# Gate logarithms and value-transpose staging in the HGRN part of the even mixer

A Trainium2 kernel in Tile, reviewed for correctness before it was run.

## The reference

~~~python
import math
import jax, jax.numpy as jnp
from jax import lax
import numpy as np
D_MODEL = 1024
BATCH = 1
SEQ = 256
DEPTH = 2
N_MIXERS = 2
N_META = 16
D_FF = 2816
CONV_WIDTH = 3
HEAD_DIM = 64
V_DIM = 2 * HEAD_DIM
N_HEADS = D_MODEL // (2 * HEAD_DIM)
ROT_DIM = HEAD_DIM // 4
ROPE_THETA = 500000.0
Q_BLOCK = 128
FRONT_PAD = Q_BLOCK - N_META
N_CONV_LAYERS = (DEPTH + N_MIXERS - 1) // N_MIXERS
N_ATTN_LAYERS = DEPTH // N_MIXERS
NORM_EPS = 1e-6
SUBLN_EPS = 1e-5
NEG_INF = -1e30
def rms_norm(t, g, eps=NORM_EPS):
    t32 = t.astype(jnp.float32)
    t32 = t32 * lax.rsqrt(jnp.mean(t32 * t32, axis=-1, keepdims=True) + eps)
    return t32.astype(t.dtype) * g.astype(t.dtype)
def swiglu(h, w_gu, w_down):
    g, u = jnp.split(h @ w_gu, 2, axis=-1)
    return (jax.nn.silu(g) * u) @ w_down
def short_conv_mixer(h, w_in, conv_w, w_out):
    b, c, xt = jnp.split(h @ w_in, 3, axis=-1)
    u = c * xt
    u = lax.conv_general_dilated(
        u, conv_w[:, None, :].astype(u.dtype),
        window_strides=(1,), padding=((CONV_WIDTH - 1, 0),),
        dimension_numbers=('NWC', 'WIO', 'NWC'),
        feature_group_count=u.shape[-1])
    return (b * u) @ w_out
def partial_rope(t, cos, sin):
    half = ROT_DIM // 2
    t1 = t[..., :half]
    t2 = t[..., half:ROT_DIM]
    c = cos[None, :, None, None, :]
    s = sin[None, :, None, None, :]
    return jnp.concatenate([t1 * c - t2 * s, t1 * s + t2 * c, t[..., ROT_DIM:]], axis=-1)
def diff_attention_mixer(h, w_qkv, lam_p, subln_g, w_o, lambda_init):
    bsz, seq_len, d = h.shape
    dt = h.dtype
    q, k, v = jnp.split(h @ w_qkv, 3, axis=-1)
    q = q.reshape(bsz, seq_len, N_HEADS, 2, HEAD_DIM)
    k = k.reshape(bsz, seq_len, N_HEADS, 2, HEAD_DIM)
    v = v.reshape(bsz, seq_len, N_HEADS, V_DIM)
    pos = jnp.arange(seq_len, dtype=jnp.float32)
    inv_freq = ROPE_THETA ** (-jnp.arange(0, ROT_DIM, 2, dtype=jnp.float32) / ROT_DIM)
    ang = pos[:, None] * inv_freq[None, :]
    cos = jnp.cos(ang).astype(dt)
    sin = jnp.sin(ang).astype(dt)
    q = partial_rope(q, cos, sin)
    k = partial_rope(k, cos, sin)
    q = jnp.pad(q, ((0, 0), (FRONT_PAD, 0), (0, 0), (0, 0), (0, 0))).transpose(0, 2, 3, 1, 4)
    k = jnp.pad(k, ((0, 0), (FRONT_PAD, 0), (0, 0), (0, 0), (0, 0))).transpose(0, 2, 3, 1, 4)
    v = jnp.pad(v, ((0, 0), (FRONT_PAD, 0), (0, 0), (0, 0))).transpose(0, 2, 1, 3)
    lp = seq_len + FRONT_PAD
    lam32 = lam_p.astype(jnp.float32)
    lam = (jnp.exp(jnp.sum(lam32[0] * lam32[1])) - jnp.exp(jnp.sum(lam32[2] * lam32[3]))
           + lambda_init)
    scale = HEAD_DIM ** -0.5
    outs = []
    for j in range(lp // Q_BLOCK):
        q0, q1 = j * Q_BLOCK, (j + 1) * Q_BLOCK
        qb = q[:, :, :, q0:q1]
        kb = k[:, :, :, :q1]
        vb = v[:, :, :q1]
        s = jnp.einsum('bhcqd,bhckd->bhcqk', qb, kb).astype(jnp.float32) * scale
        qi = jnp.arange(q0, q1)[:, None]
        ki = jnp.arange(q1)[None, :]
        mask = (ki <= qi) & (ki >= FRONT_PAD)
        p = jax.nn.softmax(jnp.where(mask, s, NEG_INF), axis=-1)
        a = p[:, :, 0] - lam * p[:, :, 1]
        outs.append(jnp.einsum('bhqk,bhkv->bhqv', a.astype(dt), vb))
    o = jnp.concatenate(outs, axis=2)[:, :, FRONT_PAD:]
    o = rms_norm(o, subln_g, SUBLN_EPS) * (1.0 - lambda_init)
    o = o.transpose(0, 2, 1, 3).reshape(bsz, seq_len, d)
    return o @ w_o
def first_inputs(seed: int = 0) -> dict:
    key = jax.random.key(seed)
    ks = jax.random.split(key, 20)
    def nrm(k, shape, scale):
        return jax.random.normal(k, shape, jnp.float32) * scale
    def gains(k, shape):
        return 1.0 + nrm(k, shape, 0.02)
    D = D_MODEL
    return {
        'x': nrm(ks[0], (BATCH, SEQ, D), 1.0),
        'meta_tokens': nrm(ks[1], (N_META, D), 1.0),
        'ln_ffn1': gains(ks[2], (DEPTH, 2, D)),
        'ffn1_w_gu': nrm(ks[3], (DEPTH, D, 2 * D_FF), D ** -0.5),
        'ffn1_w_down': nrm(ks[4], (DEPTH, D_FF, D), D_FF ** -0.5),
        'ln_mix': gains(ks[5], (DEPTH, 2, D)),
        'conv_w_in': nrm(ks[6], (N_CONV_LAYERS, D, 3 * D), D ** -0.5),
        'conv_w': nrm(ks[7], (N_CONV_LAYERS, CONV_WIDTH, D), CONV_WIDTH ** -0.5),
        'conv_w_out': nrm(ks[8], (N_CONV_LAYERS, D, D), D ** -0.5),
        'attn_w_qkv': nrm(ks[9], (N_ATTN_LAYERS, D, 3 * D), D ** -0.5),
        'attn_lambda': nrm(ks[10], (N_ATTN_LAYERS, 4, HEAD_DIM), 0.1),
        'attn_subln_g': gains(ks[11], (N_ATTN_LAYERS, V_DIM)),
        'attn_w_o': nrm(ks[12], (N_ATTN_LAYERS, D, D), D ** -0.5),
        'ln_ffn2': gains(ks[13], (DEPTH, 2, D)),
        'ffn2_w_gu': nrm(ks[14], (DEPTH, D, 2 * D_FF), D ** -0.5),
        'ffn2_w_down': nrm(ks[15], (DEPTH, D_FF, D), D_FF ** -0.5),
    }
def first_block(x, meta_tokens, ln_ffn1, ffn1_w_gu, ffn1_w_down, ln_mix,
              conv_w_in, conv_w, conv_w_out, attn_w_qkv, attn_lambda,
              attn_subln_g, attn_w_o, ln_ffn2, ffn2_w_gu, ffn2_w_down):
    bsz = x.shape[0]
    meta = jnp.broadcast_to(meta_tokens.astype(x.dtype)[None], (bsz, N_META, x.shape[-1]))
    h = jnp.concatenate([meta, x], axis=1)
    for i in range(DEPTH):
        f = swiglu(rms_norm(h, ln_ffn1[i, 0]), ffn1_w_gu[i], ffn1_w_down[i])
        h = h + 0.5 * rms_norm(f, ln_ffn1[i, 1])
        hn = rms_norm(h, ln_mix[i, 0])
        j = i // N_MIXERS
        if i % N_MIXERS == 0:
            m = short_conv_mixer(hn, conv_w_in[j], conv_w[j], conv_w_out[j])
        else:
            lambda_init = 0.8 - 0.6 * math.exp(-0.3 * i)
            m = diff_attention_mixer(hn, attn_w_qkv[j], attn_lambda[j],
                                     attn_subln_g[j], attn_w_o[j], lambda_init)
        h = h + rms_norm(m, ln_mix[i, 1])
        f = swiglu(rms_norm(h, ln_ffn2[i, 0]), ffn2_w_gu[i], ffn2_w_down[i])
        h = h + 0.5 * rms_norm(f, ln_ffn2[i, 1])
    return h[:, N_META:]
HGRN_HEADS = 4
HGRN_KEY = 128
HGRN_VAL = 128
HGRN_KW = HGRN_HEADS * HGRN_KEY
HGRN_VW = HGRN_HEADS * HGRN_VAL
HGRN_CHUNK = 64
POOL_WINDOWS = (2, 4, 8, 16)
POOL_GROUP = 128
POOL_WIDTH = POOL_GROUP * len(POOL_WINDOWS)
FOX_HEADS = 16
FOX_HEAD_DIM = 64
FOX_WIDTH = FOX_HEADS * FOX_HEAD_DIM
FOX_BLOCK = 128
EVEN_IN = 2 * HGRN_KW + 2 * HGRN_VW + 2 * POOL_WIDTH
EVEN_MIX = HGRN_VW + POOL_WIDTH
ODD_IN = 4 * FOX_WIDTH + FOX_HEADS
N_EVEN = (DEPTH + 1) // 2
N_ODD = DEPTH // 2
EPS = 1e-6
def rms_norm_2(x, g):
    xf = x.astype(jnp.float32)
    y = xf * lax.rsqrt(jnp.mean(xf * xf, axis=-1, keepdims=True) + EPS)
    return (y * g.astype(jnp.float32)).astype(x.dtype)
def hgrn2_chunked(q, k, v, logf):
    b_, s_, h_, kd = q.shape
    vd = v.shape[-1]
    nc = s_ // HGRN_CHUNK
    def to_chunks(t):
        return t.reshape(b_, nc, HGRN_CHUNK, h_, t.shape[-1]).transpose(1, 0, 3, 2, 4)
    causal = jnp.tril(jnp.ones((HGRN_CHUNK, HGRN_CHUNK), dtype=bool))
    def step(state, inp):
        qc, kc, vc, gc = inp
        cum = jnp.cumsum(gc, axis=2)
        diff = cum[:, :, :, None, :] - cum[:, :, None, :, :]
        decay = jnp.where(causal[:, :, None], jnp.exp(jnp.minimum(diff, 0.0)), 0.0)
        scores = jnp.einsum('bhtk,bhsk,bhtsk->bhts', qc, kc, decay)
        out = (jnp.einsum('bhts,bhsv->bhtv', scores, vc)
               + jnp.einsum('bhtk,bhkv->bhtv', qc * jnp.exp(cum), state))
        last = cum[:, :, -1:, :]
        state = (jnp.exp(last[:, :, 0, :])[..., None] * state
                 + jnp.einsum('bhsk,bhsv->bhkv', kc * jnp.exp(last - cum), vc))
        return state, out
    s0 = jnp.zeros((b_, h_, kd, vd), jnp.float32)
    _, out = lax.scan(step, s0, (to_chunks(q), to_chunks(k), to_chunks(v), to_chunks(logf)))
    return out.transpose(1, 0, 3, 2, 4).reshape(b_, s_, h_, vd)
def multiscale_pool(u):
    b_, s_, _ = u.shape
    groups = u.reshape(b_, s_, len(POOL_WINDOWS), POOL_GROUP)
    csum = jnp.cumsum(groups, axis=1)
    csum = jnp.concatenate([jnp.zeros_like(csum[:, :1]), csum], axis=1)
    pos = jnp.arange(s_)
    outs = []
    for gi, w in enumerate(POOL_WINDOWS):
        cg = csum[:, :, gi]
        lagged = jnp.concatenate([jnp.zeros((b_, w - 1, POOL_GROUP), cg.dtype), cg[:, :s_ - w + 1]], axis=1)
        count = jnp.minimum(pos + 1, w).astype(cg.dtype)[None, :, None]
        outs.append((cg[:, 1:] - lagged) / count - groups[:, :, gi])
    return jnp.stack(outs, axis=2)
def even_mixer(h, w_in, lower, onorm_g, pool_w, pool_scale, w_out):
    b_, s_, _ = h.shape
    proj = (h @ w_in).astype(jnp.float32)
    cuts = [HGRN_KW, 2 * HGRN_KW, 2 * HGRN_KW + HGRN_VW, 2 * HGRN_KW + 2 * HGRN_VW,
            2 * HGRN_KW + 2 * HGRN_VW + POOL_WIDTH]
    q, f, i, g_a, u, g_b = jnp.split(proj, cuts, axis=-1)
    lb = lower.astype(jnp.float32)
    forget = lb + (1.0 - lb) * jax.nn.sigmoid(f)
    logf = jnp.log(forget)
    key = 1.0 - forget
    kh = lambda t: t.reshape(b_, s_, HGRN_HEADS, HGRN_KEY)
    o_a = hgrn2_chunked(kh(q), kh(key), i.reshape(b_, s_, HGRN_HEADS, HGRN_VAL), kh(logf))
    o_a = rms_norm_2(o_a, onorm_g.reshape(HGRN_HEADS, HGRN_VAL)).reshape(b_, s_, HGRN_VW) * jax.nn.silu(g_a)
    pooled = multiscale_pool(u)
    o_b = jnp.einsum('bsgc,gcd->bsgd', pooled, pool_w.astype(jnp.float32)).reshape(b_, s_, POOL_WIDTH)
    o_b = o_b * pool_scale.astype(jnp.float32) * jax.nn.silu(g_b)
    mixed = jnp.concatenate([o_a, o_b], axis=-1).astype(h.dtype)
    return mixed @ w_out
def odd_mixer(h, w_in, b_f, qnorm_g, knorm_g, w_out):
    b_, s_, _ = h.shape
    proj = (h @ w_in).astype(jnp.float32)
    q, k, v, g, fl = jnp.split(proj, [FOX_WIDTH, 2 * FOX_WIDTH, 3 * FOX_WIDTH, 4 * FOX_WIDTH], axis=-1)
    hd = lambda t: t.reshape(b_, s_, FOX_HEADS, FOX_HEAD_DIM)
    q = rms_norm_2(hd(q), qnorm_g).transpose(0, 2, 1, 3)
    k = rms_norm_2(hd(k), knorm_g).transpose(0, 2, 1, 3)
    v = hd(v).transpose(0, 2, 1, 3)
    logf = jax.nn.log_sigmoid(fl + b_f.astype(jnp.float32))
    cumf = jnp.cumsum(logf, axis=1).transpose(0, 2, 1)
    scale = FOX_HEAD_DIM ** -0.5
    outs = []
    for blk in range(s_ // FOX_BLOCK):
        q0 = blk * FOX_BLOCK
        q1 = q0 + FOX_BLOCK
        logits = (jnp.einsum('bhqd,bhkd->bhqk', q[:, :, q0:q1], k[:, :, :q1]) * scale
                  + cumf[:, :, q0:q1, None] - cumf[:, :, None, :q1])
        mask = jnp.arange(q0, q1)[:, None] >= jnp.arange(q1)[None, :]
        probs = jax.nn.softmax(jnp.where(mask, logits, -jnp.inf), axis=-1)
        outs.append(jnp.einsum('bhqk,bhkd->bhqd', probs, v[:, :, :q1]))
    o = jnp.concatenate(outs, axis=2).transpose(0, 2, 1, 3).reshape(b_, s_, FOX_WIDTH)
    o = o * jax.nn.silu(g)
    return o.astype(h.dtype) @ w_out
def second_inputs(seed: int = 0) -> dict:
    key = jax.random.key(seed)
    ks = jax.random.split(key, 16)
    nrm = jax.random.normal
    f32 = jnp.float32
    return {
        'x': nrm(ks[0], (BATCH, SEQ, D_MODEL), f32),
        'c': nrm(ks[1], (BATCH, D_MODEL), f32),
        'norm_g': 1.0 + 0.05 * nrm(ks[2], (DEPTH, D_MODEL), f32),
        'ada_w': 0.5 * D_MODEL ** -0.5 * nrm(ks[3], (DEPTH, D_MODEL, 3 * D_MODEL), f32),
        'ada_b': 0.02 * nrm(ks[4], (DEPTH, 3 * D_MODEL), f32),
        'hgrn_lb': 0.1 * nrm(ks[5], (DEPTH + 1, HGRN_KW), f32),
        'even_w_in': D_MODEL ** -0.5 * nrm(ks[6], (N_EVEN, D_MODEL, EVEN_IN), f32),
        'hgrn_onorm_g': 1.0 + 0.05 * nrm(ks[7], (N_EVEN, HGRN_VW), f32),
        'pool_w': POOL_GROUP ** -0.5 * nrm(ks[8], (N_EVEN, len(POOL_WINDOWS), POOL_GROUP, POOL_GROUP), f32),
        'pool_scale': 1.0 + 0.05 * nrm(ks[9], (N_EVEN, POOL_WIDTH), f32),
        'even_w_out': EVEN_MIX ** -0.5 * nrm(ks[10], (N_EVEN, EVEN_MIX, D_MODEL), f32),
        'odd_w_in': D_MODEL ** -0.5 * nrm(ks[11], (N_ODD, D_MODEL, ODD_IN), f32),
        'fox_b_f': jax.random.uniform(ks[12], (N_ODD, FOX_HEADS), f32, 1.0, 4.0),
        'fox_qnorm_g': 1.0 + 0.05 * nrm(ks[13], (N_ODD, FOX_HEAD_DIM), f32),
        'fox_knorm_g': 1.0 + 0.05 * nrm(ks[14], (N_ODD, FOX_HEAD_DIM), f32),
        'odd_w_out': FOX_WIDTH ** -0.5 * nrm(ks[15], (N_ODD, FOX_WIDTH, D_MODEL), f32),
    }
def second_block(x, c, norm_g, ada_w, ada_b, hgrn_lb, even_w_in, hgrn_onorm_g, pool_w, pool_scale,
              even_w_out, odd_w_in, fox_b_f, fox_qnorm_g, fox_knorm_g, odd_w_out):
    lower = jnp.cumsum(jax.nn.softmax(hgrn_lb.astype(jnp.float32), axis=0), axis=0)
    cond = jax.nn.silu(c)
    for l in range(DEPTH):
        mod = cond @ ada_w[l] + ada_b[l]
        shift, scale, gate = jnp.split(mod, 3, axis=-1)
        h = rms_norm_2(x, norm_g[l]) * (1.0 + scale[:, None, :]) + shift[:, None, :]
        j = l // 2
        if l % 2 == 0:
            y = even_mixer(h, even_w_in[j], lower[l], hgrn_onorm_g[j], pool_w[j], pool_scale[j], even_w_out[j])
        else:
            y = odd_mixer(h, odd_w_in[j], fox_b_f[j], fox_qnorm_g[j], fox_knorm_g[j], odd_w_out[j])
        x = x + gate[:, None, :] * y
    return x
def setup_inputs(seed=0):
    out = dict(first_inputs(seed))
    for name, value in second_inputs(seed + 1).items():
        if name != "x":
            out[name + "_2"] = value
    return out
def reference(
    x, meta_tokens, ln_ffn1, ffn1_w_gu, ffn1_w_down, ln_mix, conv_w_in, conv_w, conv_w_out,
    attn_w_qkv, attn_lambda, attn_subln_g, attn_w_o, ln_ffn2, ffn2_w_gu, ffn2_w_down, c_2,
    norm_g_2, ada_w_2, ada_b_2, hgrn_lb_2, even_w_in_2, hgrn_onorm_g_2, pool_w_2, pool_scale_2,
    even_w_out_2, odd_w_in_2, fox_b_f_2, fox_qnorm_g_2, fox_knorm_g_2, odd_w_out_2,
):
    x = first_block(
        x, meta_tokens, ln_ffn1, ffn1_w_gu, ffn1_w_down, ln_mix, conv_w_in, conv_w, conv_w_out,
        attn_w_qkv, attn_lambda, attn_subln_g, attn_w_o, ln_ffn2, ffn2_w_gu, ffn2_w_down,
    )
    return second_block(
        x, c_2, norm_g_2, ada_w_2, ada_b_2, hgrn_lb_2, even_w_in_2, hgrn_onorm_g_2, pool_w_2,
        pool_scale_2, even_w_out_2, odd_w_in_2, fox_b_f_2, fox_qnorm_g_2, fox_knorm_g_2,
        odd_w_out_2,
    )
_drawn_inputs = setup_inputs
def setup_inputs(seed=0):
    import zlib
    import numpy as np
    out = dict(_drawn_inputs(seed))
    spreads = {}
    factors = {'attn_subln_g': 4.893,
     'ln_ffn2': 3.231,
     'norm_g_2': 5.641,
     'ada_b_2': 5.787,
     'hgrn_lb_2': 8.0,
     'hgrn_onorm_g_2': 8.0,
     'pool_scale_2': 8.0,
     'fox_b_f_2': 4.202,
     'fox_qnorm_g_2': 8.0,
     'fox_knorm_g_2': 8.0}
    for name, (base, spread) in spreads.items():
        noise = np.random.default_rng([zlib.crc32(name.encode()), seed]).standard_normal(out[name].shape)
        drawn = base * np.exp(spread * noise) if base else spread * noise
        out[name] = __import__('jax').numpy.asarray(drawn.astype(out[name].dtype))
    for name, factor in factors.items():
        out[name] = (out[name] * factor).astype(out[name].dtype)
    return out
~~~

## The kernel before

This version gave wrong values:

~~~text
output 0 (1, 256, 1024): relative error 1.785e-01 (under 2e-2 is asked for); farthest at (0, 61, 740): 25.230453491210938 for -91.74076843261719
~~~

Parts that the change does not touch are left out, as marked.

~~~python
import math
from collections import deque
from contextlib import ExitStack
import numpy as np
import concourse.bass as bass
import concourse.tile as tile
from concourse import mybir
F32 = mybir.dt.float32
F32R = mybir.dt.float32r
BF16 = mybir.dt.bfloat16
U32 = mybir.dt.uint32
AF = mybir.ActivationFunctionType
ARS = AF.Abs_reciprocal_sqrt
ALU = mybir.AluOpType
AX = mybir.AxisListType
P = 128
D = 1024
KT = D // P
NMETA = 16
T = 272
TX = 256
DFF = 2816
FT = DFF // P
SUB = 16
UNIT = 8
NCHUNK = 201
NUNIT = 401
NH = 6
NL = 5
ROW = 320
XCOL, HCOL = 16, 0
WARM_SUMS, WARM_NORM, WARM_START = 4, 14, 24
LAMBDA_INIT = 0.8 - 0.6 * math.exp(-0.3)
LEVELS = (1, 2, 4, 8, 16, 32, 64)
WINDOWS = (2, 4, 8, 16)
# ... lines 36 to 41 left out
CV = Cols()
# ... lines 43 to 61 left out
CT = Cols()
# ... lines 63 to 100 left out
class Weights:
# ... lines 102 to 106 left out
    def load(self, parts=(SUB,), between=None):
        t = self.pool.tile([P, SUB * P], F32, tag="raw", name=f"raw{self.c}", bufs=3)
# ... lines 109 to 124 left out
    def split(self, uh, ul):
        while self.hn <= min(uh, NUNIT - 1):
            u, self.hn = self.hn, self.hn + 1
            r = self.part(u)
            self.h[u] = self.pool.tile([P, UNIT * P], F32R, tag="wh", name=f"wh{u}", bufs=NH)
            self.nc.scalar.copy(self.h[u], r)
        while self.ln <= min(ul, NUNIT - 1):
            u, self.ln = self.ln, self.ln + 1
            r = self.part(u)
            self.l[u] = self.pool.tile([P, UNIT * P], F32R, tag="wl", name=f"wl{u}", bufs=NL)
# ... lines 135 to 138 left out
    def half(self, a):
        if a == 0:
            self.h[0] = self.pool.tile([P, UNIT * P], F32R, tag="wh", name="wh0", bufs=NH)
            self.l[0] = self.pool.tile([P, UNIT * P], F32R, tag="wl", name="wl0", bufs=NL)
# ... lines 143 to 154 left out
def build(tc, nc, ap, stop=99):
    V, A, G, PE, S = nc.vector, nc.scalar, nc.gpsimd, nc.tensor, nc.sync
# ... lines 157 to 161 left out
    def ts(e, out, a, s1, op0, s2=None, op1=None):
        if op1 is None:
            e.tensor_scalar(out=out, in0=a, scalar1=s1, scalar2=None, op0=op0)
        else:
            e.tensor_scalar(out=out, in0=a, scalar1=s1, scalar2=s2, op0=op0, op1=op1)
    sets = {AF.Silu: "silu_and_others", AF.Sigmoid: "sigmoid_and_others", AF.Exp: "natural_log_exp_and_others", AF.Ln: "natural_log_exp_and_others", ARS: "abs_reciprocal_sqrt_and_small"}
    loaded = [None]
    def table(f):
# ... lines 170 to 175 left out
    glob = tc.tile_pool(name="glob", bufs=1)
    psp = tc.tile_pool(name="psum", bufs=4, space=bass.MemoryType.PSUM)
    with glob as gp, psp as ps, tc.tile_pool(name="tmp", bufs=2) as tp, tc.manual_schedule():
        def acc(tag="acc"):
            return ps.tile([P, 512], F32, tag=tag, name=tag)
        block1 = ExitStack()
        bp = block1.enter_context(tc.tile_pool(name="block1", bufs=1))
        def tmp(tag, n=T, dt=F32, bufs=2, pool=None):
            return (pool or tp).tile([P, n], dt, tag=tag, name=tag, bufs=bufs)
        cv = gp.tile([P, CV.n], F32, name="cv")
        ct = gp.tile([P, CT.n], F32, name="ct")
        H = gp.tile([P, KT, T], F32, name="H")
        xparts = [gp.tile([P, KT * ROW], F32R, name=n) for n in ("xh", "xl")]
# ... lines 189 to 191 left out
        fs = bp.tile([P, KT, T], F32, name="fs")
        W = Weights(nc, gp, ap["wst"])
# ... lines 194 to 209 left out
        sm = gp.tile([P, 16], F32, name="sm")
# ... lines 211 to 213 left out
        V.memset(sm[:, 3:4], 2.0**-120)
        eps6, eps5, epsD, least = (sm[:, i : i + 1] for i in range(4))
        half = gp.tile([P, 4 * KT], F32, name="half")
        for n, (i, w) in enumerate(((0, "ffn1"), (0, "ffn2"), (1, "ffn1"), (1, "ffn2"))):
            ts(V, half[:, n * KT : (n + 1) * KT], cvc(f"{w}{i}1", 0, KT), 0.5, mult)
        mod = gp.tile([P, 2, 24], F32, name="mod")
        idle = gp.tile([P, 256], BF16, name="idle")
# ... lines 221 to 230 left out
        def ada(dp):
            cond = dp.tile([P, D], F32, name="cond")
# ... lines 233 to 237 left out
            def load(i):
                if i < len(steps):
                    raws[i] = dp.tile([P, D], F32, tag="aw", name="aw", bufs=2)
# ... lines 241 to 254 left out
        identb, trib = gp.tile([P, P], BF16, name="identb"), gp.tile([P, P], BF16, name="trib")
        lam, lt = gp.tile([P, 4], F32, name="lam"), tmp("bt", bufs=3)[:, :64]
        lbt = gp.tile([P, 6, 4], F32, name="lbt")
# ... lines 258 to 281 left out
        def root(out, src, dim, epscol, direct):
            if direct:
                act(out, src, ARS, scale=1.0 / dim, bias=epscol)
            else:
                act(out, src, AF.Ln, scale=1.0 / dim, bias=epscol)
                act(out, out, AF.Exp, scale=-0.5)
        def rstd_stages(src, n, dim, eps, epscol, tag="r", newton=V, pool=None, direct=False):
# ... lines 289 to 336 left out
        def boundary(st, tok, gpre, last=False, prologue=False, dst=None, hold=False):
# ... lines 338 to 344 left out
            if st is not None:
# ... lines 346 to 348 left out
                r0, v, r = (tmp(t)[:, :n] for t in ("rs1", "rs2", "r"))
                act(r0, src, ARS, scale=1.0, bias=epsD)
                if first:
                    act(v, r0, AF.Square)
# ... lines 353 to 455 left out
        def ffn(i, name, tok, pre, gpost, between=None):
            n = tok.stop - tok.start
            with tc.tile_pool(name="ffn", bufs=1) as fp:
                hh, hl = (rows(fp.tile([P, FT * ROW], F32R, name=m), HCOL, n) for m in ("hh", "hl"))
# ... lines 460 to 528 left out
        def conv(pre):
            tok = slice(0, T)
            with tc.tile_pool(name="conv", bufs=1) as cp:
                oh, ol = (rows(cp.tile([P, KT * ROW], F32R, name=m), 0, T) for m in ("oh", "ol"))
                ub = [cp.tile([P, T + 2], F32, name=f"ub{j}") for j in range(2)]
# ... lines 534 to 583 left out
        def diff_attention(pre):
            full, tok = slice(0, T), slice(NMETA, T)
            with tc.tile_pool(name="attn", bufs=1) as cp:
                oh = cp.tile([P, KT, TX], F32R, name="aoh")
                ol = cp.tile([P, KT, TX], F32R, name="aol")
                C = cp.tile([P, T], F32, name="ropec")
                Sn = cp.tile([P, T], F32, name="ropes")
                swap = [i + 8 if i < 8 else i - 8 if i < 16 else i for i in range(32)]
                def raw(p, n, tag):
                    t = cp.tile([P, n], F32, tag=tag + "0", name=tag + "0", bufs=2)
                    act(t, p, AF.Copy)
                    return t
                qz = [[cp.tile([P, TX], F32, name=f"qz{b}{c}") for c in range(2)] for b in range(2)]
                am2 = [cp.tile([P, 2 * P], F32, name=f"atm{b}") for b in range(3)]
                vm2 = [cp.tile([P, P], F32, name=f"vtm{b}") for b in range(2)]
# ... lines 599 to 603 left out
                def rope(t, tk, n, tag, e=G, halves=None):
                    sh = tmp("sh", pool=cp)[:, :n]
                    V.stream_shuffle(out=sh, in_=t, mask=swap)
                    out = cp.tile([P, n], F32, tag=tag + "2", name=tag + "2", bufs=2)
# ... lines 608 to 617 left out
                def values(h, v):
# ... lines 619 to 626 left out
                    vt = cp.tile([P, 2 * P], F32, tag="vt", name="vt", bufs=2)
# ... lines 628 to 636 left out
                def head(h, q0):
# ... lines 638 to 646 left out
                    ex0 = cp.tile([P, 2, 144], F32, tag="ex0", name="ex0", bufs=2)
                    ex1 = cp.tile([P, 2, T], F32, tag="ex1", name="ex1", bufs=2)
                    st4 = cp.tile([P, 12], F32, tag="st4", name="st4", bufs=2)
# ... lines 650 to 662 left out
                    for i, (tl, c, sc) in enumerate(views):
                        act((ex0 if tl == 0 else ex1)[:, c], sc, AF.Exp, bias=st4[:, i : i + 1], scale=0.125, accum_out=st4[:, 4 + i : 5 + i])
                    if not fast:
                        yield
# ... lines 667 to 676 left out
                    if h < KT - 2:
                        yield
                    pa, pb = acc("m"), acc("m")
                    for tl in range(2):
                        PE.transpose(pa[:, tl * P : (tl + 1) * P], ab[tl][:, 16:144], ident)
                        PE.transpose(pb[:16, tl * P : (tl + 1) * P], ab[tl][:, 0:16], ident)
                    PE.transpose(pa[:, 2 * P : 3 * P], ab[1][:, 144:272], ident)
                    at = cp.tile([P, 3 * P], F32, tag="at", name="at", bufs=3)
                    am = am2[h % 3]
                    act(at, pa[:, : 3 * P], AF.Copy)
                    act(am[:16], pb[:16, : 2 * P], AF.Copy)
                    yield
                    while h not in vts:
                        yield
                    vt = vts[h]
                    po = acc("m")[:, :TX]
                    PE.matmul(po, vt[:, 0:P], at[:, 0:TX], start=True, stop=False)
                    PE.matmul(po, vm2[h % 2], am, start=False, stop=False)
                    PE.matmul(po[:, P:], vt[:, P : 2 * P], at[:, TX:], start=False, stop=True)
                    sq = cp.tile([P, TX], F32, tag="osq", name="osq", bufs=1)
                    act(sq, po, AF.Square)
                    o = cp.tile([P, TX], F32, tag="o", name="o", bufs=2)
                    act(o, po, AF.Copy)
                    yield
                    pn = acc("m")[:, :TX]
                    PE.matmul(pn, ones, sq, start=True, stop=True)
                    if fast:
                        rn = rstd(pn, TX, P, 1e-5, eps5)
                    else:
                        rn = rstd(pn, TX, P, 1e-5, eps5, newton=G)
                        yield
                        if h < KT - 2:
                            yield
                    stt(o, o, sg, rn, mult, mult)
                    act(oh[:, h], o, AF.Copy)
                    if not fast:
                        yield
                    tt(V, ol[:, h], o, oh[:, h].bitcast(F32), sub)
                    ready.add(h)
                ready = set()
                x = xrhs(full)
                xq = xrhs(tok)
                keys = lambda part, j: [("attn_w_qkv", 0, k, part * KT + j) for k in range(KT)]
                def value(h, p):
                    v = cp.tile([P, T], F32, tag="v", name="v", bufs=2)
                    tt(V, v, p, r, mult)
                    active.append(values(h, v))
                r = None
                def norm():
                    nonlocal r
                    r = pre_rstd(pre, T)
                pk, p0, pk1, p1, pv = dense_group([keys(1, 0), keys(0, 0), keys(1, 1), keys(0, 1), keys(2, 0)], x, T, tags=("acc",) * 4 + ("m",), then=norm)
                q0, k0 = raw(p0[:, NMETA:], TX, "q"), raw(pk, T, "k")
                k1 = raw(pk1, T, "k")
                q1 = raw(p1[:, NMETA:], TX, "q")
                tt(V, C, ctc("ropeC"), r, mult)
                tt(V, Sn, ctc("ropeS"), r, mult)
                ks[0] = rope(k0, full, T, "k")
                active.append(head(0, q0))
                active.append(key(1, k1))
                value(0, pv)
                slot()
                active.append(head(1, q1))
                for h in range(2, KT):
                    active.append(key(h, raw(dense(keys(1, h), x, T), T, "k")))
                    slot()
                    q1 = raw(dense(keys(0, h), xq, TX), TX, "q")
                    slot()
                    active.append(head(h, q1))
                    if h < KT - 3:
                        pv = dense(keys(2, h - 1), x, T)
                        value(h - 1, pv)
                for h in range(KT - 3 - 1, KT):
                    pv = dense(keys(2, h), x, T)
                    slot()
                    value(h, pv)
                st = Stats(TX)
                out_proj("attn_w_o", ready_rhs(oh, ol, ready), TX, lambda m, p: post_tile(st, p, m, tok, cvc("mix11", 0, KT)), mid=ARS, tags=("acc", "acc", "acc", "m"))
                assert not active
                return st
        tok2, cols2, N2 = slice(NMETA, T), slice(2, 2 + TX), 2 + TX
        x2 = lambda k: (xh[:, k, :N2], xl[:, k, :N2])
        A2 = gp.tile([P, 2, KT], F32, name="A2")
        sh2 = gp.tile([P, KT, 2], F32, name="sh2")
        def modulation(l):
            stt(A2[:, l], mod[:, l, KT : 2 * KT], 1.0, cvc(f"ng{l}", 0, KT), add, mult)
            V.tensor_copy(sh2, mod[:, l, :KT].unsqueeze(2).to_broadcast([P, KT, 2]))
            act(xh[:, :, 0:2], sh2, AF.Copy)
            tt(V, xl[:, :, 0:2], sh2, xh[:, :, 0:2].bitcast(F32), sub)
        evp = [None]
        def scaled(p, r):
            cc = tmp("cc", 1, bufs=6)
            V.tensor_copy(cc, p[:, 0:1])
            t = tmp("ev", TX, bufs=3, pool=evp[0])
            tt(V, t, p[:, cols2], r, mult)
            return t, cc
        def evac(p, r, use):
            t, cc = scaled(p, r)
            def later():
                yield
                use(t, cc)
            g = later()
            next(g)
            active.append(g)
        def even_mixer(pre):
            with tc.tile_pool(name="even", bufs=1) as cp:
                evp[0] = cp
                inner = ExitStack()
                hp = inner.enter_context(tc.tile_pool(name="hgrn", bufs=1))
                new = lambda name, *shape, dt=F32, **k: cp.tile([P, *shape], dt, name=name, **k)
                newh = lambda name, *shape, dt=F32, **k: hp.tile([P, *shape], dt, name=name, **k)
                lev = newh("lev", len(LEVELS), P)
                cnt = new("cnt", 4, TX)
                pw = new("pw", 4, P)
                a, b = CT2.at["lev"]
                S.dma_start(out=lev, in_=ap["ctab2"][:, a:b])
                a, b = CT2.at["cnt"]
                S.dma_start(out=cnt, in_=ap["ctab2"][:, a:b])
                S.dma_start(out=pw, in_=ap["poolw"])
                both = new("eo", 32 + 2 * KT * TX, dt=F32R)[:, 32:].rearrange("p (s k t) -> p s k t", s=2, t=TX)
                oh, ol = both[:, 0], both[:, 1]
                ready = set()
                sga, sgb = new("sga", 4, TX), new("sgb", 4, TX)
                cum, q = newh("cum", 4, TX), newh("hq", 4, TX)
                ck = newh("ck", 4, TX)
                vt = new("hvt", 4, 2, P)
                pm = new("hpm", 4, 2, P)
                pc = new("hpc", 4, P)
                pads = [new(f"pad{i}", 16 + TX) for i in range(4)]
                for t in pads:
                    G.memset(t[:, :16], 0.0)
                pads = [pads[:3], [pads[3]] + pads[1:3]]
                reset = newh("reset", 4 * TX, tag="hx", bufs=4)
                kk = newh("kk", 4, TX, tag="hx", bufs=4)
                G.memset(reset, 1.0)
                G.memset(reset.rearrange("p (c t) -> p c t", t=64)[:, :, 0:1], 0.0)
                keys = lambda j: [("even_w_in_2", 0, k, j) for k in range(KT)]
                flat = lambda t: t.rearrange("p h t -> p (h t)")
                done = {"diagonal": 0, "q": 0, "levels": 0, "v": 0, "norms": 0}
                silu, raw = set(), []
                def split_o(k, o):
                    act(oh[:, k], o, AF.Copy)
                    yield
                    tt(V, ol[:, k], o, oh[:, k].bitcast(F32), sub)
                    ready.add(k)
                def pooled(j, pads, e):
                    yield
                    w, a = 1, 0
                    while w < WINDOWS[j]:
                        b = 1 if a != 1 else 2
                        tt(e, pads[b][:, 16:], pads[a][:, 16:], pads[a][:, 16 - w : 16 - w + TX], add)
                        a, w = b, 2 * w
                    t = new("pl", TX, tag="pl", bufs=3)
                    tt(e, t, pads[a][:, 16:], cnt[:, j], mult)
                    tt(e, t, t, pads[0][:, 16:], sub)
                    for _ in range(4):
                        yield
                    while (5, j) not in silu:
                        yield
                    pp = acc("m")[:, :TX]
                    PE.matmul(pp, pw[:, j], t, start=True, stop=True)
                    yield
                    stt(t, pp, cvc("pscale", j), sgb[:, j], mult, mult)
                    yield
                    yield from split_o(4 + j, t)
                cumf = flat(cum)
                todo = (1, 2, 4, 8, 16, 32, 64, 128)
                def gates():
                    yield
                    for h in range(4):
                        act(cum[:, h], cum[:, h], AF.Identity, scale=oml[:, h : h + 1], bias=lb[:, h : h + 1])
                    ts(V, cum, cum, 2.0**-63, ALU.max, 1.0, ALU.min)
                    yield
                    ts(V, kk, cum, -1.0, mult, 1.0, add)
                    act(cum, cum, AF.Ln)
                    act(ck, kk, AF.Ln, bias=least)
                    yield
                    V.tensor_tensor_scan(out=cumf, data0=reset, data1=cumf, initial=0.0, op0=mult, op1=add)
                    tt(V, ck, cum, ck, sub)
                    yield
                    for i, m in enumerate(todo):
                        while i - done["levels"] >= 4 or i == 3 and not done["diagonal"]:
                            yield
                        active.append(level(m))
                        if i == 0:
                            active.append(diagonal())
                        yield
                    while done["levels"] < len(todo) or done["v"] < 4:
                        yield
                    inner.close()
                    hp2 = inner.enter_context(tc.tile_pool(name="hgrn_out", bufs=1))
                    for h in (0, 2):
                        active.append(heads(h, hp2))
                        yield
                        yield
                def level(m):
                    x = newh("hx", 4, TX, tag="hx", bufs=4)
                    v4 = lambda t: t.rearrange("p h (b two m) -> p (h b) two m", two=2, m=m)
                    if m <= 32:
                        c, k, xv = v4(cum), v4(ck), v4(x)
                        mid = c[:, :, 0, m - 1 : m].to_broadcast([P, 4 * TX // (2 * m), m])
                        tt(G, xv[:, :, 0], mid, k[:, :, 0], sub)
                        tt(V, xv[:, :, 1], c[:, :, 1], mid, sub)
                        yield
                        act(x, x, AF.Exp)
                    else:
                        part = lambda t, i, n=1: t[:, :, 64 * i : 64 * (i + n)]
                        last = lambda i: cum[:, :, 64 * i + 63 : 64 * i + 64].to_broadcast([P, 4, 64])
                        if m == 64:
                            for i in (0, 2):
                                tt(G, part(x, i), last(i), part(ck, i), sub)
                            yield
                            for i in range(2):
                                act(v4(x)[:, :, i], v4(cum)[:, :, 1] if i else v4(x)[:, :, 0], AF.Exp)
                        else:
                            s01 = newh("s01", 4, 1)
                            tt(G, s01, last(0)[:, :, 0:1], last(1)[:, :, 0:1], add)
                            tt(G, part(x, 0), s01.to_broadcast([P, 4, 64]), part(ck, 0), sub)
                            tt(G, part(x, 1), last(1), part(ck, 1), sub)
                            tt(V, part(x, 3), part(cum, 3), last(2), add)
                            yield
                            act(part(x, 2), part(cum, 2), AF.Exp)
                            act(part(x, 3), part(x, 3), AF.Exp)
                            act(part(x, 0, 2), part(x, 0, 2), AF.Exp)
                    yield
                    while done["q"] < 4:
                        yield
                    tt(V, v4(x)[:, :, 1], v4(x)[:, :, 1], v4(q)[:, :, 1], mult)
                    yield
                    yield
                    if m == 1:
                        yield
                    if m == 128:
                        p = acc("m")
                        for h in range(4):
                            PE.matmul(p[:, h * P : (h + 1) * P], x[:, h, :P], x[:, h, P:], start=True, stop=True)
                        act(pc.rearrange("p h t -> p (h t)"), p, AF.Copy)
                    else:
                        while not done["diagonal"]:
                            yield
                        mask = lev[:, LEVELS.index(m)].bitcast(U32).unsqueeze(1).to_broadcast([P, 4, P])
                        for hh in range(2):
                            if hh:
                                yield
                            out, pv = scores(hh, x, x)
                            V.copy_predicated(out, mask, pv)
                    done["levels"] += 1
                def scores(hh, a, b):
                    p = acc("m")
                    for i in range(4):
                        h, s = 2 * hh + i // 2, slice(i % 2 * P, (i % 2 + 1) * P)
                        PE.matmul(p[:, i * P : (i + 1) * P], a[:, h, s], b[:, h, s], start=True, stop=True)
                    return pm[:, 2 * hh : 2 * hh + 2].rearrange("p h c t -> p (h c) t"), p.rearrange("p (i t) -> p i t", t=P)
                def diagonal():
                    while done["q"] < 4:
                        yield
                    yield
                    yield
                    yield
                    for hh in range(2):
                        out, pv = scores(hh, kk, q)
                        tt(V, out, pv, ident.unsqueeze(1).to_broadcast([P, 4, P]), mult)
                    done["diagonal"] = 1
                def values(h, it):
                    yield
                    pt = acc("m")
                    for c in range(2):
                        PE.transpose(pt[:, c * P : (c + 1) * P], it[:, c * P : (c + 1) * P], ident)
                    act(vt[:, h].rearrange("p c t -> p (c t)"), pt[:, :TX], AF.Copy)
                    done["v"] += 1
                def gating():
                    while raw:
                        part, h = raw.pop(0)
                        t = (sga if part == 3 else sgb)[:, h]
                        act(t, t, AF.Silu)
                        silu.add((part, h))
                        yield
                def heads(h0, hp2):
                    po = acc("m")
                    for i in range(2):
                        h, c = h0 + i, i * TX
                        PE.matmul(po[:, c : c + P], vt[:, h, 0], pm[:, h, 0], start=True, stop=True)
                        PE.matmul(po[:, c + P : c + TX], vt[:, h, 0], pc[:, h], start=True, stop=False)
                        PE.matmul(po[:, c + P : c + TX], vt[:, h, 1], pm[:, h, 1], start=False, stop=True)
                    sq = hp2.tile([P, 2 * TX], F32, tag="hsq", name="hsq", bufs=2)
                    act(sq, po, AF.Square)
                    o = hp2.tile([P, 2 * TX], F32, tag="ho", name="ho", bufs=2)
                    act(o, po, AF.Copy)
                    yield
                    pn = acc("m")
                    PE.matmul(pn, ones, sq, start=True, stop=True)
                    yield
                    g = rstd_stages(pn, 2 * TX, P, 1e-6, eps6, newton=G, pool=hp2)
                    next(g)
                    done["norms"] += 1
                    if h0:
                        active.append(gating())
                    yield
                    rn = yield from g
                    yield
                    yield
                    yield
                    yield
                    for i in range(2):
                        h, v = h0 + i, o[:, i * TX : (i + 1) * TX]
                        stt(v, v, cvc("onorm", h), rn[:, i * TX : (i + 1) * TX], mult, mult)
                    while (3, h0 + 1) not in silu:
                        yield
                    yield
                    for i in range(2):
                        h, v = h0 + i, o[:, i * TX : (i + 1) * TX]
                        tt(G, v, v, sga[:, h], mult)
                    yield
                    yield
                    yield
                    for i in range(2):
                        yield from split_o(h0 + i, o[:, i * TX : (i + 1) * TX])
                def use(part, h, t, cc):
                    if part == 0:
                        act(q[:, h], t, AF.Identity, bias=cc)
                        done["q"] += 1
                    elif part == 2:
                        it = tmp("sq", bufs=3)[:, :TX]
                        act(it, t, AF.Identity, bias=cc)
                        active.append(values(h, it))
                    elif part == 4:
                        act(pads[h % 2][0][:, 16:], t, AF.Identity, bias=cc)
                        active.append(pooled(h, pads[h % 2], G))
                    else:
                        late = done["norms"] == 2
                        act((sga if part == 3 else sgb)[:, h], t, AF.Silu if late else AF.Identity, bias=cc)
                        silu.add((part, h)) if late else raw.append((part, h))
                r = None
                def norm():
                    nonlocal r
                    r = pre_rstd(pre, TX, True)
                fs4 = dense_group([keys(j) for j in (4, 5, 6, 7, 0)], x2, N2, tags=("acc",) * 4 + ("m",), then=norm)
                for h in range(4):
                    t, cc = scaled(fs4[h], r)
                    act(cum[:, h], t, AF.Sigmoid, bias=cc)
                early = [fs4[4], dense(keys(1), x2, N2, "m")]
                active.append(gates())
                for j in (0, 1, 2, 3, 8, 9, 10, 11, 12, 13, 19, 14, 18, 15, 17, 16, 23, 22, 21, 20):
                    p = early.pop(0) if early else dense(keys(j), x2, N2)
                    evac(p, r, lambda t, cc, j=j: use(*divmod(j, 4), t, cc))
                    slot()
                pre = Stats(TX)
                modulation(1)
                def low(m):
                    stt(xl[:, m, cols2], H[:, m, tok2], A2[:, 1, m : m + 1], xh[:, m, cols2].bitcast(F32), mult, sub)
                def finish(m, p):
                    table(AF.Ln)
                    h = H[:, m, tok2]
                    stt(h, p, mod[:, 0, 2 * KT + m : 2 * KT + m + 1], h, mult, add)
                    if stop > 6:
                        g = A2[:, 1, m : m + 1]
                        if m:
                            low(m - 1)
                        act(xh[:, m, cols2], h, AF.Copy, scale=g)
                        pre.add(h)
                        if m == KT - 1:
                            low(m)
                out_proj("even_w_out_2", ready_rhs(oh, ol, ready), TX, finish, ahead=False, tags=("acc", "acc", "acc", "m"))
                assert not active
                inner.close()
                return pre
        def odd_mixer(pre):
            with tc.tile_pool(name="odd", bufs=1) as cp:
                evp[0] = cp
                new = lambda name, *shape, dt=F32, **k: cp.tile([P, *shape], dt, name=name, **k)
                both = new("oo", 32 + 2 * KT * TX, dt=F32R)[:, 32:].rearrange("p (s k t) -> p s k t", s=2, t=TX)
                oh, ol = both[:, 0], both[:, 1]
                ready = set()
                sg = new("osg", KT, TX)
                sel = new("sel", 16, dt=F32R)
                tt(G, sel, ident[:, 0:16], ident[:, 32:48], add)
                qz = [[new(f"oqz{b}{i}", TX) for i in range(2)] for b in range(2)]
                for b in range(2):
                    G.memset(qz[b][0][64:], 0.0)
                    G.memset(qz[b][1][:64], 0.0)
                row = lambda name, n=TX, dt=F32: cp.tile([16, n], dt, name=name)
                z, mn, e, u, cf = row("z"), row("mn"), row("e"), row("u"), row("cf")
                on = row("on")
                G.memset(on, 1.0)
                nc2 = cp.tile([P, 384], F32R, name="nc2")
                G.memset(nc2.bitcast(F32), 0.0)
                nch, ncl = nc2[:16], nc2[32:48]
                cq = new("cq", 2, 16)
                blk = ctc("blk")
                def log_forget(t, cc):
                    act(cc[:16], cc[:16], AF.Identity, bias=cvc("bf")[:16])
                    act(z, t[:16], AF.Identity, bias=cc[:16])
                    yield
                    stt(mn, z, -1.0, z, mult, ALU.min)
                    yield
                    act(e, mn, AF.Exp)
                    yield
                    ts(V, u, e, 1.0, add)
                    yield
                    act(mn, u, AF.Ln)
                    table(AF.Silu)
                    yield
                    stt(e, u, -1.0, e, add, sub)
                    stt(z, z, 0.0, mn, ALU.min, sub)
                    tt(V, z, z, e, add)
                    V.tensor_tensor_scan(out=cf, data0=on, data1=z, initial=0.0, op0=mult, op1=add)
                    yield
                    for dst, src in ((slice(0, P), cf[:, :P]), (slice(P, 3 * P), cf)):
                        act(nch[:, dst], src, AF.Copy, scale=-1.0)
                    yield
                    p = acc("m")
                    for tl in range(2):
                        PE.transpose(p[:, tl * 16 : tl * 16 + 16], cf[:, tl * P : (tl + 1) * P], ident[:16, :16])
                    yield
                    for dst, src in ((slice(0, P), cf[:, :P]), (slice(P, 3 * P), cf)):
                        stt(ncl[:, dst], src, -1.0, nch[:, dst].bitcast(F32), mult, sub)
                    V.tensor_copy(cq.rearrange("p c h -> p (c h)"), p[:, :32])
                    for j in range(KT):
                        while j >= done[0]:
                            yield
                        act(sg[:, j], sg[:, j], AF.Silu, bias=cg[:, j : j + 1])
                        if j % 2:
                            yield
                    done[1] = 1
                done = [0, 0]
                cg = new("cg", KT)
                vts = {}
                def values(j, v):
                    yield
                    pt = acc("m")
                    for c in range(2):
                        PE.transpose(pt[:, c * P : (c + 1) * P], v[:, c * P : (c + 1) * P], ident)
                    vt = new("fvt", 2, P, tag="fvt", bufs=3)
                    act(vt.rearrange("p c t -> p (c t)"), pt[:, :TX], AF.Copy)
                    yield
                    vts[j] = vt
                def pair(j, qk, sq):
                    last = j == KT - 1
                    yield
                    while not done[1]:
# ... lines 1117 to 1134 left out
                    for i in range(2):
# ... lines 1136 to 1153 left out
                        for sc, ex, st in work[-1:]:
                            act(ex[:, :P], sc[:, :P], AF.Exp, bias=st[:, 0:1], accum_out=st[:, 2:3])
                            act(ex[:, P:], sc[:, P:], AF.Exp, bias=st[:, 1:2], accum_out=st[:, 3:4])
                    if j < KT - 2:
                        yield
# ... lines 1159 to 1204 left out
                def value(j):
                    def use(t, cc):
                        v = new("fv", TX, tag="fv", bufs=2)
                        act(v, t, AF.Identity, bias=cc)
                        active.append(values(j, v))
                    evac(dense(keys(2 * KT + j), x2, N2), r, use)
                    slot()
                for j in range(KT):
                    qk = new("qk", 2, TX, tag="qk", bufs=3)
                    sq = new("fsq", 2, TX, tag="fsq", bufs=2)
                    def use(t, cc, part, qk=qk, sq=sq):
                        act(sq[:, part], t, AF.Square, bias=cc)
                        act(qk[:, part], t, AF.Identity, bias=cc)
                    for part in range(2):
                        evac(dense(keys(part * KT + j), x2, N2), r, lambda t, cc, part=part, use=use: use(t, cc, part))
# ... lines 1220 to 1322 left out
def program(stop=99):
# ... lines 1324 to 1335 left out
    ap = {n: nc.dram_tensor(n, s, F32, kind="ExternalInput").ap() for n, s in shapes.items()}
    ap["out"] = nc.dram_tensor("out", (P, KT, TX), F32, kind="ExternalOutput").ap()
# ... lines 1338 to 1349 left out
~~~

## The change

The log of the key gate is now taken directly from `kk`, without the per-partition bias column, so that ACTIVATE has one pointer operand fewer. The value transposes are issued one scheduling step later, so that the tensor engine does not wait on an `it` tile the scalar engine has only just produced. The arithmetic of the decay levels, the diagonal and the output heads is meant to stay as it was.

~~~diff
--- before.py
+++ after.py
@@ -848,9 +848,9 @@
                     ts(V, cum, cum, 2.0**-63, ALU.max, 1.0, ALU.min)
                     yield
                     ts(V, kk, cum, -1.0, mult, 1.0, add)
                     act(cum, cum, AF.Ln)
-                    act(ck, kk, AF.Ln, bias=least)
+                    act(ck, kk, AF.Ln)
                     yield
                     V.tensor_tensor_scan(out=cumf, data0=reset, data1=cumf, initial=0.0, op0=mult, op1=add)
                     tt(V, ck, cum, ck, sub)
                     yield
@@ -937,8 +937,9 @@
                         out, pv = scores(hh, kk, q)
                         tt(V, out, pv, ident.unsqueeze(1).to_broadcast([P, 4, P]), mult)
                     done["diagonal"] = 1
                 def values(h, it):
+                    yield
                     yield
                     pt = acc("m")
                     for c in range(2):
                         PE.transpose(pt[:, c * P : (c + 1) * P], it[:, c * P : (c + 1) * P], ident)
~~~

## The check

The check is the build for the chip, then a run in the instruction-level simulator with its race detector on. The run must end, and the outputs must be finite and agree with the reference within bounds. The ways it can end:

A. it passes
B. a data race: two accesses to the same memory (SBUF, PSUM or DRAM) that nothing orders, a PSUM bank conflict among them
C. a semaphore race: a wait that different increments can meet, or an increment or clear that is not ordered with a wait and can change what the wait sees
D. deadlock or hang: instructions wait on each other for ever, whether the build finds the cycle, the simulator stops, or the run times out
E. NaN or inf turns up in an output or on the way
F. wrong values: finite, but they differ from the reference by more than the check allows
G. a read of memory that was never written or still holds another tile's data, or an access out of bounds
H. the build refuses the kernel: no space, an operand or instruction that the hardware rules do not allow, or a check of the builder such as low-precision accumulation
I. the chip stops the program with an error

## The review, before the run

**Domain of the second logarithm (least trusted).** `ts(V, cum, cum, 2.0**-63, ALU.max, 1.0, ALU.min)` bounds the forget gate below by 2^-63 and above by exactly 1. Then `ts(V, kk, cum, -1.0, mult, 1.0, add)` forms 1 - forget, which is exactly 0 wherever the gate has rounded to 1. The smallest nonzero `kk` is about 2^-24. A bias of 2^-120 therefore changes nothing except at `kk == 0`, where it gives about -83.2. The new `act(ck, kk, AF.Ln)` has no floor there.

**Does `kk == 0` occur?**
- `norm_g_2` is multiplied by 5.641 and the modulation has a spread near 0.32, so the normalized input has an rms of about 5.9.
- `even_w_in_2` has scale D^-0.5, so the forget logits have a standard deviation near 5.9.
- With a lower bound near 1/3, the gate rounds to 1 above a logit of about 17, which is 2.8 to 2.9 standard deviations.
- That is roughly 0.2% of 256 x 512 = 131072 entries, or a few hundred zeros. Without the scaling, logits stay near 5 and no zero would appear.

**What a zero does.** The Trainium skill's "ScalarE activation tables" page says a ±0 after the affine takes the function's special result. For a logarithm the expected result is -inf. `tt(V, ck, cum, ck, sub)` turns that into +inf, and `mid - ck` or `last(i) - ck` in `level` gives -inf.

`act(x, x, AF.Exp)` then yields 0, the correct weight for a zero key. No inf - inf arises: `cum` is finite through the lower clamp, and the query half uses only `cum`. The matmuls see only zeros and finite numbers. The output could therefore be finite, but `ck` and the exponents are infinite on the way. A run that requires finite intermediates stops at this ACTIVATE.

**If infinities are tolerated.** If `least` still holds 2^-120 at this point, only the `kk == 0` terms change, from about e^-83 to 0, which is negligible. The earlier relative error of 0.1785 would in that case remain, unless the table had returned a bad value for Ln(2^-120). That argument lies far below the 2^-63 floor used for the other logarithm, so it cannot be excluded entirely.

**Extra `yield` in `values`.** `it = tmp("sq", bufs=3)` now stays live one step longer. Taking one step per column, the tile for j=8 is written in that step. `values` waits in the steps for j=9 and j=10 and transposes in the step for j=11. Its generator stands in `active` ahead of the one that writes the fourth tile, so three buffers just suffice. Extra steps inside `dense` would only shorten the life.

**PSUM.** `pt = acc("m")` is still allocated after the yields and evacuated at once by `act(vt[:, h]...)`. No accumulator is held across the new yield. The tag has four buffers, and `scores` consumes its own tile immediately.

**Completion of `gates`.** It waits on `done["levels"] < len(todo) or done["v"] < 4`. Each of four `values` generators still increments once. They finish around j=13 or 14 of a list that continues through many more columns, so `inner.close()` and `heads` are still reached.

**Ordering.** `it`, `vt`, `ck` and `kk` are ordinary tiles with tracked dependencies. The edit adds no semaphore, alias or raw address. Shapes and dtypes are unchanged.

**Leftover.** `least` and its memset remain but are harmless here.

Chances: A 0.12, B 0.01, C 0.01, D 0.04, E 0.55, F 0.24, G 0.01, H 0.01, I 0.01.

Forecast: E.

## The result

The version produced NaN or inf.

~~~text
NonfiniteError: dt.float32@kk_12787_set:[[1024, 128], [1, 1024]]_acted has 259 nonfinite elements, 0.197601318359375%
~~~

## The repair

A later version passed the same check. Against the failing version:

~~~diff
--- before.py
+++ after.py
@@ -843,19 +843,20 @@
                 todo = (1, 2, 4, 8, 16, 32, 64, 128)
                 def gates():
                     yield
                     for h in range(4):
                         act(cum[:, h], cum[:, h], AF.Identity, scale=oml[:, h : h + 1], bias=lb[:, h : h + 1])
                     ts(V, cum, cum, 2.0**-63, ALU.max, 1.0, ALU.min)
                     yield
                     ts(V, kk, cum, -1.0, mult, 1.0, add)
                     act(cum, cum, AF.Ln)
-                    act(ck, kk, AF.Ln)
+                    ts(V, ck, kk, 2.0**-63, ALU.add)
+                    act(ck, ck, AF.Ln)
                     yield
                     V.tensor_tensor_scan(out=cumf, data0=reset, data1=cumf, initial=0.0, op0=mult, op1=add)
                     tt(V, ck, cum, ck, sub)
                     yield
                     for i, m in enumerate(todo):
                         while i - done["levels"] >= 4 or i == 3 and not done["diagonal"]:
                             yield
                         active.append(level(m))
                         if i == 0:
~~~

## Why

**The fault.** Three lines of `gates` make it:

- `ts(V, cum, cum, 2.0**-63, ALU.max, 1.0, ALU.min)` lets the forget gate be exactly 1.
- `ts(V, kk, cum, -1.0, mult, 1.0, add)` then forms 1 - forget, which is exactly 0 wherever the gate is 1. It cannot be negative, because of the clamp at 1.
- `act(ck, kk, AF.Ln)` takes the logarithm of that zero. The change had removed `bias=least`, the only thing between the zero and the logarithm.

**The arithmetic.** fp32 values just below 1 are 2^-24 apart, so `kk` is either 0 or at least 2^-24. The inputs produce saturated gates because `norm_g_2` is multiplied by 5.641, which puts the standard deviation of the forget logits near 5.9. A gate rounds to 1 above a logit of about 17, or about 2.9 standard deviations, which is roughly 0.2% of the entries.

The tool's message agrees. It names `kk` with pattern `[[1024, 128], [1, 1024]]`, which is 128 partitions by 4 x 256 columns, or 131072 elements. Of these, 259 are nonfinite, or 0.1976%. The suffix `_acted` fits the result of the activation on `kk`. The run stops there, before `tt(V, ck, cum, ck, sub)` or any exponent formed from `ck` in `level`.

**The repair.** `ts(V, ck, kk, 2.0**-63, ALU.add)` puts a floor under the argument, and `act(ck, ck, AF.Ln)` takes the logarithm of the floored copy. The smallest nonzero `kk`, 2^-24, has a spacing of 2^-47, so adding 2^-63 rounds away. Only the zeros change.

A zero key now gives ln(2^-63), about -43.7. In `level` the exponent of a key position is, for `m` up to 32, `mid - ck`, that is `mid - cum` plus ln `kk`, and `mid - cum` is at most 0. The levels 64 and 128 put `last(i)` or `s01` in the place of `mid`, and that difference is at most 0 too. The weight is therefore at most about 1e-19, where a key of exactly 0 gives 0. This cures the fault: the argument stays positive, and the version with this floor passed the check. `kk` itself is left unfloored, and `diagonal` still multiplies by the exact zeros.

**Unrelated.** The extra `yield` in `values` did not cause the nonfinite values. The repair's diff leaves it in place, and that version passed.

**What is not settled.** The version before the change was meant to have a floor too, 2^-120, through `bias=least`, but `least` and `qg8` are both `sm[:, 3:4]`, and `mixer_constants` writes `qg` times 0.125, about 1, into that column before `gates` runs. It reached the comparison, so its logarithm was finite there, but its relative error was 1.785e-01. By the two diffs, the passing version differs from it in what is added to `kk` before the logarithm (its size and the place where it is added) and in the extra `yield`.

The old version therefore took the logarithm of about 1 + `kk`, which is wrong for every key, not only where `kk` is 0. This is the likely source of the earlier error, and it does not need a wrong Ln at 2^-120. The other logarithm in `gates` is clamped at 2^-63 and takes no bias column. No run separates the floor from the `yield`. Keeping `bias=` with a column of its own that holds 2^-63 is a smaller variant, not run.

## On a chip

Whether the failing version does harm there is not shown. The Trainium skill's "ScalarE: Activation LUTs" page says that ±0 after the affine takes a per-function constant and that exp of -Inf measures 0, but it does not give Ln's constant for zero. If that constant is -inf, the code makes the weight of a zero key exactly 0, as the reference has it; if it is anything else, the weights may be wrong.

## The review in hindsight

The review forecast E and named the right line. The deciding step was to follow the clamp's upper end of exactly 1 into `kk`, and then to ask from the scale of `norm_g_2` whether the zero occurs. Its estimate of "a few hundred zeros" met 259 in the run. It also saw that the output itself might stay finite and that a check on intermediates would stop at the ACTIVATE.

One weak spot is the sentence that the kk == 0 terms change "from about e^-83 to 0, which is negligible". It rests on `least` still holding 2^-120, which it does not after `mixer_constants`. The review marked a bad table value at 2^-120 as something that "cannot be excluded entirely", but the column that `least` shares with `qg8` is the likelier source of the earlier error. This did not affect the forecast.

## What to carry to other kernels

When a bias, epsilon or clamp in front of a logarithm is removed, find the smallest value its argument can take, exact zero included, and estimate from the real input scales how often it occurs. A tiny additive floor that rounds away for every other value may exist only for the zeros. A finite output does not save a run that checks intermediates: an infinity that a later exponential would turn into 0 still stops it.
